# Two-layer encoder: neighbourhood attention, dilated attention and SwiGLU feed-forward

A Trainium2 kernel in Tile, and a series of changes to it. Each change is traced through the code, then its result is given.

The kernel keeps the transposed activations in `rx` as a high and a low `F32R` part, and `mm3` forms each step of a projection from three matmuls on those parts and the like parts of the weights. Neighbourhood attention and then dilated attention run over eight head pairs: scores go to `s` banks, softmax runs on VectorE, ScalarE and GpSimd, transposes go to `t` banks, and the value products collect in one `o` bank. In `gate_up` each of 22 feed-forward blocks uses one PSUM bank, whose left and right 256 columns hold the terms of a Strassen-like scheme; `first(f)` runs two blocks ahead of `rest(f)`. SBUF arenas are cut into slots by `ring`, which only cycles through fixed slices. Tile derives the semaphores from the accesses in code order, and it orders accesses to one PSUM bank of a tile among themselves.

## The reference

~~~python
import jax, jax.numpy as jnp
from jax import lax
import numpy as np
D_MODEL = 1024
BATCH = 1
SEQ = 512
DEPTH = 2
N_HEADS = 16
HEAD_DIM = D_MODEL // N_HEADS
N_MIXERS = 2
GRID_W = 64
NA_ROWS = 8
NA_COLS = 16
DIL_GROUPS = ((128, 1), (512, 4), (2048, 16))
N_GROUPS = len(DIL_GROUPS)
BAND_BLOCK = 128
D_FF = -(-8 * D_MODEL // (3 * 256)) * 256
RMS_EPS = 1e-6
NEG_INF = -1e30
N_A_LAYERS = (DEPTH + 1) // 2
N_B_LAYERS = DEPTH // 2
kernel_name = "hybrid_natten_dilated_encoder"
def rms_norm(x, g):
    xf = x.astype(jnp.float32)
    y = xf * lax.rsqrt(jnp.mean(xf * xf, axis=-1, keepdims=True) + RMS_EPS)
    return (y * g.astype(jnp.float32)).astype(x.dtype)
def alibi_slopes(n):
    return 2.0 ** (-8.0 * jnp.arange(1, n + 1, dtype=jnp.float32) / n)
def swiglu(x, w_gate, w_up, w_down):
    return (jax.nn.silu(x @ w_gate) * (x @ w_up)) @ w_down
def neighbourhood_attention(x, w_qkv, w_o, rpb):
    b, s, _ = x.shape
    rows = s // GRID_W
    kh = min(NA_ROWS, rows)
    qkv = (x @ w_qkv).reshape(b, rows, GRID_W, 3, N_HEADS, HEAD_DIM)
    q, k, v = (jnp.transpose(qkv[:, :, :, i], (0, 3, 1, 2, 4)) for i in range(3))
    q = q * HEAD_DIM ** -0.5
    col = jnp.arange(GRID_W)
    col_start = jnp.clip(col - NA_COLS // 2, 0, GRID_W - NA_COLS)
    col_mask = (col[None, :] >= col_start[:, None]) & (col[None, :] < col_start[:, None] + NA_COLS)
    col_idx = jnp.clip(col[None, :] - col[:, None] + NA_COLS - 1, 0, 2 * NA_COLS - 2)
    rpb_cols = rpb.astype(jnp.float32)[:, :, col_idx]
    def row_block(i):
        rs = jnp.clip(i - kh // 2, 0, rows - kh)
        qi = lax.dynamic_index_in_dim(q, i, axis=2, keepdims=False)
        kr = lax.dynamic_slice_in_dim(k, rs, kh, axis=2)
        vr = lax.dynamic_slice_in_dim(v, rs, kh, axis=2)
        bias = lax.dynamic_slice_in_dim(rpb_cols, rs - i + NA_ROWS - 1, kh, axis=1)
        sc = jnp.einsum('bhqd,bhrkd->bhqrk', qi, kr).astype(jnp.float32)
        sc = sc + jnp.transpose(bias, (0, 2, 1, 3))[None]
        sc = jnp.where(col_mask[:, None, :], sc, NEG_INF)
        p = jax.nn.softmax(sc.reshape(b, N_HEADS, GRID_W, kh * GRID_W), axis=-1).reshape(sc.shape)
        return jnp.einsum('bhqrk,bhrkd->bhqd', p.astype(vr.dtype), vr)
    o = lax.map(row_block, jnp.arange(rows))
    o = jnp.transpose(o, (1, 0, 3, 2, 4)).reshape(b, s, D_MODEL)
    return o @ w_o
def banded_attention(q, k, v, radius, slope_dist):
    n, h, l, dh = q.shape
    nb = -(-l // BAND_BLOCK)
    lp = nb * BAND_BLOCK
    qb = jnp.pad(q, ((0, 0), (0, 0), (0, lp - l), (0, 0))).reshape(n, h, nb, BAND_BLOCK, dh)
    def key_blocks(t):
        tp = jnp.pad(t, ((0, 0), (0, 0), (radius, lp - l + BAND_BLOCK - radius), (0, 0)))
        tp = tp.reshape(n, h, nb + 1, BAND_BLOCK, dh)
        return jnp.concatenate([tp[:, :, :-1], tp[:, :, 1:]], axis=3)
    kb, vb = key_blocks(k), key_blocks(v)
    qi = jnp.arange(lp).reshape(nb, BAND_BLOCK)
    kj = jnp.arange(nb)[:, None] * BAND_BLOCK - radius + jnp.arange(2 * BAND_BLOCK)[None, :]
    dist = jnp.abs(qi[:, :, None] - kj[:, None, :])
    valid = (dist <= radius) & (kj[:, None, :] >= 0) & (kj[:, None, :] < l)
    sc = jnp.einsum('nhbqd,nhbkd->nhbqk', qb, kb).astype(jnp.float32)
    sc = sc - slope_dist[None, :, None, None, None] * dist.astype(jnp.float32)
    sc = jnp.where(valid, sc, NEG_INF)
    lse = jax.nn.logsumexp(sc, axis=-1)
    p = jnp.exp(sc - lse[..., None])
    o = jnp.einsum('nhbqk,nhbkd->nhbqd', p.astype(vb.dtype), vb)
    return o.reshape(n, h, lp, dh)[:, :, :l], lse.reshape(n, h, lp)[:, :, :l]
def dilated_attention(x, w_qkv, w_o):
    b, s, _ = x.shape
    qkv = (x @ w_qkv).reshape(b, s, N_GROUPS, 3, N_HEADS, HEAD_DIM)
    slopes = alibi_slopes(N_HEADS)
    outs, lses = [], []
    for g, (window, dil) in enumerate(DIL_GROUPS):
        radius = window // (2 * dil)
        l = s // dil
        def to_sub(t):
            t = jnp.transpose(t.reshape(b, l, dil, N_HEADS, HEAD_DIM), (0, 2, 3, 1, 4))
            return t.reshape(b * dil, N_HEADS, l, HEAD_DIM)
        q, k, v = (to_sub(qkv[:, :, g, i]) for i in range(3))
        o, lse = banded_attention(q * HEAD_DIM ** -0.5, k, v, radius, slopes * dil)
        o = jnp.transpose(o.reshape(b, dil, N_HEADS, l, HEAD_DIM), (0, 3, 1, 2, 4)).reshape(b, s, N_HEADS, HEAD_DIM)
        lse = jnp.transpose(lse.reshape(b, dil, N_HEADS, l), (0, 3, 1, 2)).reshape(b, s, N_HEADS)
        outs.append(o)
        lses.append(lse)
    alpha = jax.nn.softmax(jnp.stack(lses, axis=0), axis=0)
    o = jnp.einsum('gbsh,gbshd->bshd', alpha, jnp.stack(outs, axis=0).astype(jnp.float32)).astype(x.dtype)
    return o.reshape(b, s, D_MODEL) @ w_o
def setup_inputs(seed: int = 0) -> dict:
    key = jax.random.key(seed)
    ks = jax.random.split(key, 14)
    d = D_MODEL
    def w(k, shape, fan_in):
        return jax.random.normal(k, shape, jnp.float32) * fan_in ** -0.5
    def gain(k):
        return 1.0 + 0.02 * jax.random.normal(k, (DEPTH, d), jnp.float32)
    return {
        "x": jax.random.normal(ks[0], (BATCH, SEQ, d), jnp.float32),
        "norm_mix_pre": gain(ks[1]),
        "norm_mix_post": gain(ks[2]),
        "norm_ffn_pre": gain(ks[3]),
        "norm_ffn_post": gain(ks[4]),
        "na_w_qkv": w(ks[5], (N_A_LAYERS, d, 3 * d), d),
        "na_w_o": w(ks[6], (N_A_LAYERS, d, d), d),
        "na_rpb": 0.5 * jax.random.normal(ks[7], (N_A_LAYERS, N_HEADS, 2 * NA_ROWS - 1, 2 * NA_COLS - 1), jnp.float32),
        "dil_w_qkv": w(ks[8], (N_B_LAYERS, d, N_GROUPS * 3 * d), d),
        "dil_w_o": w(ks[9], (N_B_LAYERS, d, d), d),
        "ffn_w_gate": w(ks[10], (DEPTH, d, D_FF), d),
        "ffn_w_up": w(ks[11], (DEPTH, d, D_FF), d),
        "ffn_w_down": w(ks[12], (DEPTH, D_FF, d), D_FF),
    }
def reference(x, norm_mix_pre, norm_mix_post, norm_ffn_pre, norm_ffn_post, na_w_qkv, na_w_o, na_rpb,
              dil_w_qkv, dil_w_o, ffn_w_gate, ffn_w_up, ffn_w_down):
    for layer in range(DEPTH):
        j = layer // N_MIXERS
        h = rms_norm(x, norm_mix_pre[layer])
        if layer % N_MIXERS == 0:
            h = neighbourhood_attention(h, na_w_qkv[j], na_w_o[j], na_rpb[j])
        else:
            h = dilated_attention(h, dil_w_qkv[j], dil_w_o[j])
        x = x + rms_norm(h, norm_mix_post[layer])
        h = rms_norm(x, norm_ffn_pre[layer])
        x = x + rms_norm(swiglu(h, ffn_w_gate[layer], ffn_w_up[layer], ffn_w_down[layer]), norm_ffn_post[layer])
    return x
_drawn_inputs = setup_inputs
def setup_inputs(seed=0):
    import zlib
    import numpy as np
    out = dict(_drawn_inputs(seed))
    spreads = {}
    factors = {'norm_ffn_post': 3.418}
    for name, (base, spread) in spreads.items():
        noise = np.random.default_rng([zlib.crc32(name.encode()), seed]).standard_normal(out[name].shape)
        drawn = base * np.exp(spread * noise) if base else spread * noise
        out[name] = __import__('jax').numpy.asarray(drawn.astype(out[name].dtype))
    for name, factor in factors.items():
        out[name] = (out[name] * factor).astype(out[name].dtype)
    return out
~~~

## The kernel

This version passes the check below.

~~~python
from contextlib import ExitStack, contextmanager
from itertools import cycle
import numpy as np
import concourse.bass as bass
import concourse.tile as tile
from concourse import mybir
from concourse._compat import with_exitstack
from concourse.masks import make_identity
F32 = mybir.dt.float32
F32R = mybir.dt.float32r
AF = mybir.ActivationFunctionType
ALU = mybir.AluOpType
P = 128
SEQ = 512
D = 1024
KD = D // P
NT = SEQ // P
HEADS = 16
HD = 64
PAIRS = HEADS // 2
FT = 22
COLS = 64
ROWS = 8
EPS = 1e-6
NEG = -1e30
BIG = 3.0e38
X1A, X1B, X2B, D1, S2, S4, S3 = range(7)
BANKS = {"pp": 2, "s": 3, "t": 2, "o": 1}
SLOPES = [float(np.float32(2.0) ** np.float32(-8.0 * (h + 1) / HEADS)) for h in range(HEADS)]
@with_exitstack
def encoder_kernel(ctx: ExitStack, tc: tile.TileContext, a: dict, out: bass.AP):
    nc = tc.nc
    act, dve, pool, pe = nc.scalar, nc.vector, nc.gpsimd, nc.tensor
    cpool = ctx.enter_context(tc.tile_pool(name="cpool", bufs=1))
    wpool = ctx.enter_context(tc.tile_pool(name="wpool", bufs=5))
    psum = ctx.enter_context(tc.tile_pool(name="psum", bufs=1, space=bass.MemoryType.PSUM))
    dpool = ctx.enter_context(tc.tile_pool(name="dpool", bufs=1, space=bass.MemoryType.DRAM))
    ident = cpool.tile([P, P], F32, name="ident")
    make_identity(nc, ident)
    mhalf = cpool.tile([P, 1], F32, name="mhalf")
    dve.memset(mhalf, -0.5)
    spill = [dpool.tile([NT, P, D], F32, name=f"spill{i}") for i in range(3)]
    def bank(use, name):
        return psum.tile([P, 512], F32, tag=use, name=name, bufs=BANKS[use])
    rx = cpool.tile([P, 14 * D], F32R, name="rx")
    @contextmanager
    def arena(name, n, side="left", dtype=F32):
        with tc.tile_pool(name=f"p_{name}", bufs=1, side=side) as pool_:
            yield pool_.tile([P, n], dtype, name=name)
    def ring(mem, start, n, bufs):
        return cycle([mem[:, start + i * n:start + (i + 1) * n] for i in range(bufs)])
    def small(name, n=1):
        return cpool.tile([P, n], F32, tag=f"small{n}", name=name, bufs=16)
    def load(src, name):
        raw = wpool.tile([P, D], F32, tag="raw", name=f"r_{name}", bufs=3)
        nc.sync.dma_start(raw, src)
        return raw
    def split(h, l, src):
        act.activation(h, src, AF.Copy)
        dve.tensor_sub(l, src, h.bitcast(F32))
        return h, l
    def wslot(name):
        return tuple(wpool.tile([P, D], F32R, tag=f"w{i}", name=f"{i}_{name}") for i in "hl")
    def unit(src, name, hl=None):
        return split(*(hl or wslot(name)), load(src, name))
    def mm3(o, s, m, start, stop):
        i = pe.matmul(o, s[0], m[1], start=start, stop=False, skip_group_check=True)
        pe.matmul(o, s[1], m[0], start=False, stop=False, skip_group_check=True)
        pe.matmul(o, s[0], m[0], start=False, stop=stop, skip_group_check=True)
        return i
    def after(i, j):
        tc.add_manual_dep(i.ins, j.ins.name,
                          mybir.DependencyInfo(mybir.DependencyClass.NoSync, mybir.DependencyReason.DATA),
                          reason="start flag")
    def both(hl, *ix):
        return hl[0][ix], hl[1][ix]
    ALL = slice(None)
    def proj(o, u, x):
        for k in range(KD):
            mm3(o, both(u, ALL, slice(k * P, (k + 1) * P)), both(x, ALL, k, ALL), k == 0, k == KD - 1)
    def gain(g, row):
        nc.gpsimd.dma_start(g, bass.AP(tensor=row.tensor, offset=row.offset, ap=[[0, P], [1, D]]))
        return g
    def rstd_of(m0, m1, name):
        v = small(f"v_{name}")
        if m1 is None:
            dve.tensor_scalar(v, m0, EPS, None, op0=ALU.add)
        else:
            dve.tensor_scalar(v, m0, m1, EPS, op0=ALU.add, op1=ALU.add)
        r = small(f"rs_{name}")
        pool.tensor_tensor(r, v, mhalf, op=ALU.pow)
        return r
    def prenorm(h, x, g, name):
        m = small(f"m_{name}")
        act.activation(h, x, AF.Square, scale=1.0 / 32.0, accum_out=m)
        r = rstd_of(m, None, name)
        dve.scalar_tensor_tensor(h, x, r, g, op0=ALU.mult, op1=ALU.mult)
        return h
    def transposed(dst, src, name):
        p = bank("t", f"tr_{name}")
        for k in range(4):
            pe.transpose(p[:, k * P:(k + 1) * P], src[:, k * P:(k + 1) * P], ident)
        p3 = p.rearrange("p (k t) -> p k t", k=4)
        act.activation(dst[0], p3, AF.Copy)
        dve.tensor_sub(dst[1], p3, dst[0].bitcast(F32))
    def transposed_all(x, h, t, name):
        for hf in range(2):
            transposed(both(x, ALL, slice(4 * hf, 4 * hf + 4), slice(t * P, (t + 1) * P)),
                       h[:, hf * 512:hf * 512 + 512], f"{name}_{hf}")
    def postnorm(sq, y, g, x, name):
        m0, m1 = small(f"ym0_{name}"), small(f"ym1_{name}")
        act.activation(sq[:, :512], y[0], AF.Square, scale=1.0 / 32.0, accum_out=m0)
        act.activation(sq[:, 512:], y[1], AF.Square, scale=1.0 / 32.0, accum_out=m1)
        r = rstd_of(m0, m1, "y" + name)
        for hf in range(2):
            s = slice(hf * 512, hf * 512 + 512)
            dve.scalar_tensor_tensor(sq[:, s], y[hf], r, g[:, s], op0=ALU.mult, op1=ALU.mult)
        dve.tensor_add(x, x, sq)
    def v_quarter(vt, units, name, x):
        u = [unit(units[kk], f"{name}{kk}") for kk in range(2)]
        vt = vt.rearrange("p (t c) -> p t c", t=NT)
        for t2 in range(2):
            p = bank("pp", f"vp_{name}_{t2}")
            for tt in range(2):
                t = 2 * t2 + tt
                for k in range(KD):
                    mm3(p[:, tt * 256:(tt + 1) * 256], both(x, ALL, k, slice(t * P, (t + 1) * P)),
                        both(u[k // 4], ALL, slice((k % 4) * 256, (k % 4 + 1) * 256)),
                        k == 0, k == KD - 1)
            act.activation(vt[:, 2 * t2:2 * t2 + 2, :], p.rearrange("p (t c) -> p t c", t=2), AF.Copy)
        return vt
    def proj_unit(src, name, x):
        u = unit(src, name)
        p = bank("pp", f"pp_{name}")
        proj(p, u, x)
        return p
    def split_q(qt, p, wrap=0):
        qt = qt.rearrange("p (h t) -> p h t", h=2)
        q = qt[:, :, wrap:]
        act.activation(q[0:64, 0], p[0:64], AF.Copy, scale=0.125)
        act.activation(q[64:128, 1], p[64:128], AF.Copy, scale=0.125)
        dve.scalar_tensor_tensor(q[64:128, 0], p[0:64], 0.125, q[0:64, 0].bitcast(F32),
                                 op0=ALU.mult, op1=ALU.subtract)
        dve.scalar_tensor_tensor(q[0:64, 1], p[64:128], 0.125, q[64:128, 1].bitcast(F32),
                                 op0=ALU.mult, op1=ALU.subtract)
        if wrap:
            pool.tensor_copy(qt[:, :, 0:wrap], qt[:, :, SEQ:].bitcast(F32))
        return qt
    def split_k(k, kl, p):
        k = k.rearrange("p (h t) -> p h t", h=2)
        act.activation(k[0:64, 0], p[0:64], AF.Copy)
        act.activation(k[64:128, 1], p[64:128], AF.Copy)
        dve.tensor_copy(k[64:128, 0], p[0:64])
        dve.tensor_copy(k[0:64, 1], p[64:128])
        dve.tensor_sub(kl[0:64], p[0:64], k[0:64, 0].bitcast(F32))
        dve.tensor_sub(kl[64:128], p[64:128], k[64:128, 1].bitcast(F32))
        return k, kl
    def score3(o, q, kd, kl, hd, qs, ks):
        r = slice(64 * hd, 64 * hd + 64)
        pe.matmul(o, q[(ALL, hd) + qs], kd[(ALL, hd) + ks], start=True, stop=False)
        pe.matmul(o, q[(r, hd) + qs], kl[(r,) + ks], start=False, stop=True)
    def out_proj(w, rv, layer, src, us, rings, gains):
        rbig, rhn, rcomb = rings
        g1 = gain(gains[0], a["g_mix_post"][layer])
        g2 = gain(gains[1], a["g_ffn_pre"][layer])
        us = [unit(w[k], f"wo{k}_{layer}", us[k - 5] if k > 4 else None) for k in range(KD)]
        hs = {}
        for t in range(NT):
            nm = f"o{layer}_{t}"
            y = [bank(("pp", "s")[t % 2], f"y{nm}_{hf}") for hf in range(2)]
            for k in range(KD):
                for hf in range(2):
                    mm3(y[hf], both(rv[k], ALL, slice(t * P, (t + 1) * P)),
                        both(us[k], ALL, slice(hf * 512, hf * 512 + 512)), k == 0, k == KD - 1)
            x, hs[t] = next(rbig), next(rhn)
            nc.gpsimd.dma_start(x, src[t])
            postnorm(hs[t], y, g1, x, nm)
            nc.gpsimd.dma_start(spill[2 * layer][t], x)
            prenorm(hs[t], x, g2, nm)
            def put(i, v):
                transposed(both(xs[i], ALL, ALL, slice(t % 2 * P, t % 2 * P + P)), v, f"{nm}_{i}")
            ha, hb = hs[t][:, :512], hs[t][:, 512:]
            if t < 2:
                put(X1A, ha)
                put(X1B, hb)
            else:
                h1a, h1b = hs[t - 2][:, :512], hs[t - 2][:, 512:]
                d1, s2, s4, s3 = (next(rcomb) for _ in range(4))
                pool.tensor_sub(d1, ha, hb)
                put(D1, d1)
                pool.tensor_sub(s2, d1, h1a)
                put(S2, s2)
                pool.tensor_add(s4, s2, h1b)
                put(S4, s4)
                pool.tensor_sub(s3, h1a, ha)
                put(S3, s3)
                put(X2B, hb)
    def gate_up(layer, xs, hid, fg, dm):
        wg, wu = a["wg"], a["wu"]
        ru_, t_ = ring(fg, 0, D, 3), ring(fg, 3 * D, D, 2)
        g_, u_, p5_ = ring(fg, 5 * D, 512, 3), ring(fg, 6 * D + 512, 512, 2), ring(fg, 7 * D + 512, 256, 2)
        dh, dl = ring(dm, 0, 512, 2), ring(dm, D, 512, 2)
        rg, ru, wa, b, g = {}, {}, {}, {}, {}
        def prod(o, w, c, i, start):
            i_ = []
            for k in range(4):
                i_.append(mm3(o, both(w, ALL, slice(c * 512 + k * P, c * 512 + k * P + P)),
                    both(xs[i], ALL, k, ALL), start and k == 0, k == 3))
            return i_[0]
        def first(f):
            rg[f], ru[f] = load(wg[layer, f], f"g{layer}_{f}"), next(ru_)
            nc.sync.dma_start(ru[f], wu[layer, f])
            wa[f] = split(*wslot(f"a{layer}_{f}"), rg[f])
            b[f] = bank(("pp", "s")[f % 2], f"gu{layer}_{f}")
            g[f] = next(g_)
            p1 = prod(b[f][:, :256], wa[f], 0, X1A, True)
            after(prod(b[f][:, 256:], wa[f], 1, X1B, False), p1)
            act.activation(g[f][:, :256], b[f][:, 256:], AF.Copy)
            dve.tensor_add(g[f][:, :256], g[f][:, :256], b[f][:, :256])
            dve.memset(b[f][:, 256:], 0.0)
        def rest(f):
            t12, t34 = next(t_), next(t_)
            pool.tensor_add(t12[:, :512], rg[f][:, :512], ru[f][:, :512])
            dve.tensor_add(t12[:, 512:], t12[:, :512], ru[f][:, 512:])
            w12 = split(*wslot(f"b{layer}_{f}"), t12)
            w22 = split(next(dh), next(dl), ru[f][:, 512:])
            pool.tensor_add(t34[:, :512], ru[f][:, :512], ru[f][:, 512:])
            dve.tensor_add(t34[:, 512:], t12[:, 512:], rg[f][:, 512:])
            w34 = split(*wslot(f"c{layer}_{f}"), t34)
            left, right = b[f][:, :256], b[f][:, 256:]
            u, p5 = next(u_), next(p5_)
            prod(right, w12, 0, D1, False)
            act.activation(p5, right, AF.Copy)
            prod(left, w12, 1, S2, False)
            prod(right, w22, 0, S4, False)
            act.activation(u[:, :256], right, AF.Copy)
            dve.tensor_sub(u[:, :256], u[:, :256], left)
            prod(left, w34, 0, S3, False)
            dve.tensor_sub(u[:, 256:], p5, left)
            prod(left, w34, 1, X2B, False)
            act.activation(g[f][:, :256], g[f][:, :256], AF.Silu)
            act.activation(g[f][:, 256:], left, AF.Silu)
            dve.tensor_mul(hid[f], g[f], u)
        ahead = 2
        for f in range(FT + ahead):
            if f < FT:
                first(f)
            if f >= ahead:
                rest(f - ahead)
    def down(layer, hid, hl_, rings, gains):
        rbig, rhn = rings
        gp = gain(gains[0], a["g_ffn_post"][layer])
        if layer == 0:
            gn = gain(gains[1], a["g_mix_pre"][1])
        use = ("t", "t", "pp", "pp", "s", "s", "s", "o")
        y = [[bank(use[2 * t + hf], f"yd{layer}_{t}_{hf}") for hf in range(2)] for t in range(NT)]
        tail = 4
        def operands(f):
            hl = next(hl_)
            return split(hl[:, :512], hl[:, 512:], hid[f]), unit(a["wd"][layer, f], f"d{layer}_{f}")
        def dmm(t, f, h, ud):
            for hf in range(2):
                mm3(y[t][hf], both(h, ALL, slice(t * P, (t + 1) * P)),
                    both(ud, ALL, slice(hf * 512, hf * 512 + 512)), f == 0, f == FT - 1)
        for f in range(FT - tail):
            h, ud = operands(f)
            for t in range(NT):
                dmm(t, f, h, ud)
        ops = [operands(f) for f in range(FT - tail, FT)]
        for t in range(NT):
            for f in range(FT - tail, FT):
                dmm(t, f, *ops[f - FT + tail])
            xt, h = next(rbig), next(rhn)
            nc.gpsimd.dma_start(xt, spill[2 * layer][t])
            postnorm(h, y[t], gp, xt, f"d{layer}_{t}")
            if layer == 1:
                nc.sync.dma_start(out[t], xt)
            else:
                nc.gpsimd.dma_start(spill[1][t], xt)
                transposed_all(x, prenorm(h, xt, gn, f"n{layer}_{t}"), t, f"n{layer}_{t}")
    x = tuple(rx[:, i * 4 * D:(i + 1) * 4 * D].rearrange("p (k t) -> p k t", k=KD) for i in range(2))
    xs = [tuple(rx[:, (2 * i + j) * D:(2 * i + j + 1) * D].rearrange("p (k t) -> p k t", k=4) for j in range(2))
          for i in range(7)]
    spare = 8 * D
    def rv_of(mem):
        return [tuple(mem[:, (2 * i + j) * 512:(2 * i + j + 1) * 512] for j in range(2)) for i in range(KD)]
    def mix_out(layer, w, rv, src):
        with arena(f"ep{layer}", 10 * D, "right") as ep:
            with arena(f"op{layer}", 6 * D, dtype=F32R) as op:
                us = [(op[:, 2 * i * D:(2 * i + 1) * D], op[:, (2 * i + 1) * D:(2 * i + 2) * D]) for i in range(3)]
                out_proj(w, rv, layer, src, us, (ring(ep, 0, D, 3), ring(ep, 3 * D, D, 4), ring(ep, 7 * D, 512, 2)),
                         (ep[:, 8 * D:9 * D], ep[:, 9 * D:10 * D]))
    def ffn(layer):
        with arena(f"hid{layer}", FT * 512, "right") as hm:
            hid = [hm[:, f * 512:(f + 1) * 512] for f in range(FT)]
            with arena(f"fg{layer}", 8 * D) as fg, arena(f"dm{layer}", 2 * D, dtype=F32R) as dm:
                gate_up(layer, xs, hid, fg, dm)
            with arena(f"ed{layer}", 8 * D) as ed:
                down(layer, hid, ring(rx, spare, D, 5), (ring(ed, 0, D, 3), ring(ed, 3 * D, D, 3)),
                     (ed[:, 6 * D:7 * D], ed[:, 7 * D:8 * D]))
    with arena("ea", 7 * D) as ea:
        rbig, rhn = ring(ea, 0, D, 3), ring(ea, 3 * D, D, 3)
        g0 = gain(ea[:, 6 * D:], a["g_mix_pre"][0])
        for t in range(NT):
            xt = next(rbig)
            nc.sync.dma_start(xt, a["x_cols"][t])
            transposed_all(x, prenorm(next(rhn), xt, g0, f"a{t}"), t, f"a{t}")
    stack = ExitStack()
    rv = rv_of(stack.enter_context(arena("rv0", 8 * D, dtype=F32R)))
    inner = ExitStack()
    ap = inner.enter_context(arena("ap0", 4 * D + 6784, "right"))
    bias_, p_, pt_ = ring(ap, 4 * D, 384, 3), ring(ap, 4 * D + 1152, 512, 4), ring(ap, 4 * D + 3200, 896, 4)
    q_, k_, kl_ = ring(rx, spare, 1152, 2), ring(rx, spare + 2304, D, 2), ring(rx, spare + 4352, 512, 2)
    vq = [v_quarter(ap[:, qd * D:(qd + 1) * D], a["na_v"][qd], f"n{qd}", x) for qd in range(4)]
    for j in range(PAIRS):
        q = split_q(next(q_), proj_unit(a["na_qk"][j], f"nq{j}", x), 64)
        kd, kl = split_k(next(k_), next(kl_), proj_unit(a["na_qk"][8 + j], f"nk{j}", x))
        o = bank("o", f"o0_{j}")
        pts = []
        for hd in range(2):
            h = 2 * j + hd
            bt = next(bias_)
            nc.gpsimd.dma_start(bt, a["na_bias"][h])
            pr = [next(p_) for i in range(2)]
            mn = small(f"mn0_{h}", 4)
            sm = small(f"sm0_{h}", 4)
            rc = small(f"rc0_{h}", 4)
            sb = [bank("s", f"s0_{h}_{i}") for i in range(2)]
            kw = kd[:, hd].rearrange("p (b t) -> p b t", b=4)[:, 0:4:3, :]
            kwl = kl[64 * hd:64 * hd + 64].rearrange("p (b t) -> p b t", b=4)[:, 0:4:3, :]
            pe.matmul(sb[0][:, 0:256], q[:, hd, 0:P], kw, start=True, stop=False)
            pe.matmul(sb[0][:, 0:256], q[64 * hd:64 * hd + 64, hd, 0:P], kwl, start=False, stop=True)
            for i in range(3):
                dst = sb[(i + 1) // 2][:, ((i + 1) % 2) * 256:((i + 1) % 2) * 256 + 256]
                score3(dst, q, kd, kl, hd, (slice(P + P * i, 2 * P + P * i),), (slice(P * i, P * i + 256),))
            for e in range(2):
                r = slice(64 * e, 64 * e + 64)
                dve.tensor_tensor_reduce(pr[0][r, 0:128], sb[0][r, 128 - 128 * e:256 - 128 * e], bt[r, 256:384],
                                         -1.0, BIG, ALU.add, ALU.min, mn[r, 0:1])
            views = [pr[0][:, 0:128], pr[0][:, 128:384], pr[1][:, 0:256], pr[1][:, 256:512]]
            for i in range(3):
                src = sb[(i + 1) // 2][:, ((i + 1) % 2) * 256:((i + 1) % 2) * 256 + 256]
                dve.tensor_tensor_reduce(views[i + 1], src, bt[:, 0:256], -1.0, BIG, ALU.add, ALU.min,
                                         mn[:, i + 1:i + 2])
            for i in range(4):
                act.activation(views[i], views[i], AF.Exp, bias=mn[:, i:i + 1], scale=-1.0,
                               accum_out=sm[:, i:i + 1])
            dve.reciprocal(rc, sm)
            for i in range(4):
                pool.tensor_scalar(views[i], views[i], rc[:, i:i + 1], 1.0, op0=ALU.mult, op1=ALU.mult)
            ta, tb = bank("t", f"ta0_{h}"), bank("t", f"tb0_{h}")
            eT = views[0]
            pe.transpose(ta[:, 0:64], eT[64:128, :], ident[64:128, 64:128])
            pe.transpose(ta[:, 64:192], views[1][:, 0:128], ident)
            pe.transpose(ta[:, 192:320], views[1][:, 128:256], ident)
            pe.transpose(ta[:, 320:448], views[2][:, 0:128], ident)
            pe.transpose(tb[:, 0:128], views[2][:, 128:256], ident)
            pe.transpose(tb[:, 128:256], views[3][:, 0:128], ident)
            pe.transpose(tb[:, 256:384], views[3][:, 128:256], ident)
            pe.transpose(tb[:, 384:448], eT[0:64, :], ident[0:64, 0:64])
            pt = next(pt_)
            act.activation(pt[:, 0:448], ta[:, 0:448], AF.Copy)
            dve.tensor_copy(pt[:, 448:896], tb[:, 0:448])
            pts.append(pt)
        for n, (kt, q0, p0, nq) in enumerate(((0, 0, 0, 192), (1, 64, 192, 256), (2, 192, 448, 256),
                                              (3, 320, 704, 192))):
            for hd in range(2):
                c = (2 * j + hd) % 4 * 64
                pe.matmul(o[64 * hd:64 * hd + 64, q0:q0 + nq],
                          vq[j // 2][:, kt, c:c + 64], pts[hd][:, p0:p0 + nq],
                          start=n == 0, stop=n == 3, skip_group_check=True)
        o4 = o.rearrange("p (m r i) -> p m r i", r=4, i=ROWS)
        rh, rl = (v.rearrange("p (r m i) -> p m r i", r=4, i=ROWS) for v in rv[j])
        act.activation(rh, o4, AF.Copy)
        dve.tensor_sub(rl, o4, rh.bitcast(F32))
    inner.close()
    mix_out(0, a["na_o"], rv, a["x_cls"])
    stack.close()
    ffn(0)
    rv = rv_of(stack.enter_context(arena("rv1", 8 * D, dtype=F32R)))
    ap = inner.enter_context(arena("ap1", 16512, "right"))
    v_, f_ = ring(ap, 0, D, 4), ring(ap, 4 * D, 512, 4)
    pt_, p_ = ring(ap, 6 * D, 1536, 3), ring(ap, 6 * D + 4608, 768, 3)
    bias_, dist = ring(ap, 6 * D + 6912, 1152, 2), ap[:, 6 * D + 9216:]
    q_, k_, kl_ = ring(rx, spare, D, 2), ring(rx, spare + 2 * D, D, 2), ring(rx, spare + 4 * D, 512, 2)
    nc.gpsimd.dma_start(dist, a["dist"])
    for qd in range(4):
        vg = [v_quarter(next(v_), a["dil_v"][g, qd], f"d{g}_{qd}", x) for g in range(3)]
        for j in (2 * qd, 2 * qd + 1):
            q0 = split_q(next(q_), proj_unit(a["dil_qk"][0, 0, j], f"dq0_{j}", x))
            kd, kl = split_k(next(k_), next(kl_), proj_unit(a["dil_qk"][0, 1, j], f"dk0_{j}", x))
            qf, kf = [], []
            for g in (1, 2):
                qf.append(next(f_))
                act.activation(qf[-1], proj_unit(a["dil_qk"][g, 0, j], f"dq{g}_{j}", x), AF.Copy, scale=0.125)
                kf.append(next(f_))
                dve.tensor_copy(kf[-1], proj_unit(a["dil_qk"][g, 1, j], f"dk{g}_{j}", x))
            o = bank("o", f"o1_{j}")
            bts = []
            for hd in range(2):
                bt = next(bias_)
                pool.tensor_scalar(bt, dist, SLOPES[2 * j + hd], 1.0, op0=ALU.mult, op1=ALU.mult)
                bts.append(bt)
            for hf in range(2):
                pts = []
                for hd in range(2):
                    h = 2 * j + hd
                    bt = bts[hd]
                    rw = slice(64 * hd, 64 * hd + 64)
                    pt = next(pt_).rearrange("p (k c t) -> p k c t", k=6, c=2)
                    pts.append(pt)
                    for c2 in range(2):
                        c = 2 * hf + c2
                        cs = slice(c * P, (c + 1) * P)
                        nm = f"{h}_{c}"
                        s1, s2 = bank("s", f"s1_{nm}"), bank("s", f"s2_{nm}")
                        score3(s1, q0, kd, kl, hd, (cs,), (ALL,))
                        for g in range(2):
                            pe.matmul(s2[:, g * P:(g + 1) * P], qf[g][rw, cs], kf[g][rw, cs],
                                      start=True, stop=True)
                        pr = next(p_)
                        ma, mb, sm, rc = (small(f"{n}_{nm}") for n in ("ma", "mb", "sm", "rc"))
                        dve.tensor_tensor_reduce(pr[:, :512], s1, bt[:, (3 - c) * P:(7 - c) * P], -1.0, BIG,
                                                 ALU.add, ALU.min, ma)
                        dve.tensor_tensor_reduce(pr[:, 512:], s2[:, :256], bt[:, 896:], -1.0, ma,
                                                 ALU.add, ALU.min, mb)
                        act.activation(pr, pr, AF.Exp, bias=mb, scale=-1.0, accum_out=sm)
                        dve.reciprocal(rc, sm)
                        pool.tensor_scalar(pr, pr, rc, 1.0, op0=ALU.mult, op1=ALU.mult)
                        ta, tb = bank("t", f"ta1_{nm}"), bank("t", f"tb1_{nm}")
                        for k in range(4):
                            pe.transpose(ta[:, k * P:(k + 1) * P], pr[:, k * P:(k + 1) * P], ident)
                        for k in range(2):
                            pe.transpose(tb[:, k * P:(k + 1) * P], pr[:, (4 + k) * P:(5 + k) * P], ident)
                        act.activation(pt[:, 0:4, c2, :], ta.rearrange("p (k t) -> p k t", k=4), AF.Copy)
                        dve.tensor_copy(pt[:, 4:6, c2, :], tb[:, :256].rearrange("p (k t) -> p k t", k=2))
                vs = [slice((2 * j + hd) % 4 * 64, (2 * j + hd) % 4 * 64 + 64) for hd in range(2)]
                rs = [slice(64 * hd, 64 * hd + 64) for hd in range(2)]
                for k in range(4):
                    for hd in range(2):
                        pe.matmul(o[rs[hd], hf * 256:hf * 256 + 256], vg[0][:, k, vs[hd]], pts[hd][:, k],
                                  start=hf == 0 and k == 0, stop=False, skip_group_check=True)
                for c2 in range(2):
                    c = 2 * hf + c2
                    for g in (1, 2):
                        for hd in range(2):
                            pe.matmul(o[rs[hd], c * P:(c + 1) * P], vg[g][:, c, vs[hd]], pts[hd][:, 3 + g, c2],
                                      start=False, stop=hf == 1 and c2 == 1 and g == 2, skip_group_check=True)
            act.activation(rv[j][0], o, AF.Copy)
            dve.tensor_sub(rv[j][1], o, rv[j][0].bitcast(F32))
    inner.close()
    mix_out(1, a["dil_o"], rv, spill[1])
    stack.close()
    ffn(1)
def _blocks(w, cols):
    n = w.shape[1] // cols
    return w.reshape(KD, P, n, cols).transpose(2, 1, 0, 3).reshape(n, P, KD * cols)
def _v_units(w):
    return w.reshape(2, 4, P, 4, 256).transpose(3, 0, 2, 1, 4).reshape(4, 2, P, D)
def _na_bias(rpb):
    pad = np.concatenate([rpb, np.full((HEADS, 15, 1), NEG, rpb.dtype)], axis=2)
    cq, i = np.divmod(np.arange(P), ROWS)
    cc, r = np.divmod(np.arange(256), ROWS)
    ri = r[None] - i[:, None] + 7
    rel = cc[None] - cq[:, None]
    inner = pad[:, ri, np.where((rel >= 0) & (rel < 16), rel + 7, 31)]
    cc, r = np.divmod(np.arange(P), ROWS)
    ri = r[None] - i[:, None] + 7
    edge = pad[:, ri, cc[None] - (cq % 8)[:, None] + np.where(cq < 8, 7, 15)[:, None]]
    return np.concatenate([inner, edge], axis=2)
def _dist():
    m, i = np.divmod(np.arange(P), ROWS)
    d = 64 * (i[:, None] - i[None]) + 4 * (m[:, None] - m[None])
    blocks = []
    for e in range(7):
        s = np.abs(d + 3 - e)
        blocks.append(np.where(s <= 64, -s, NEG))
    s = np.abs(d)
    blocks.append(np.where(s <= 256, -s, NEG))
    blocks.append(np.where(s % 16 == 0, -s, NEG))
    return np.concatenate(blocks, axis=1).astype(np.float32)
def kernel(x, norm_mix_pre, norm_mix_post, norm_ffn_pre, norm_ffn_post, na_w_qkv, na_w_o, na_rpb,
           dil_w_qkv, dil_w_o, ffn_w_gate, ffn_w_up, ffn_w_down):
    import concourse.bacc as bacc
    from concourse.bass_utils import run_bass_kernel_spmd
    x = np.asarray(x)[0]
    na_w, dil_w = np.asarray(na_w_qkv)[0], np.asarray(dil_w_qkv)[0]
    dq = dil_w.reshape(D, 3, 3, D)
    arrays = {
        "x_cols": x.reshape(ROWS, COLS, D).transpose(1, 0, 2).reshape(NT, P, D),
        "x_cls": x.reshape(ROWS, 16, 4, D).transpose(2, 1, 0, 3).reshape(NT, P, D),
        "g_mix_pre": norm_mix_pre,
        "g_mix_post": norm_mix_post,
        "g_ffn_pre": norm_ffn_pre,
        "g_ffn_post": norm_ffn_post,
        "na_qk": _blocks(na_w[:, :2 * D], P),
        "na_v": _v_units(na_w[:, 2 * D:]),
        "na_o": np.asarray(na_w_o)[0].reshape(KD, P, D),
        "na_bias": _na_bias(np.asarray(na_rpb)[0]),
        "dil_qk": np.stack([np.stack([_blocks(dq[:, g, i], P) for i in range(2)]) for g in range(3)]),
        "dil_v": np.stack([_v_units(dq[:, g, 2]) for g in range(3)]),
        "dil_o": np.asarray(dil_w_o)[0].reshape(KD, P, D),
        "dist": _dist(),
        "wg": np.stack([_blocks(w, P) for w in np.asarray(ffn_w_gate)]),
        "wu": np.stack([_blocks(w, P) for w in np.asarray(ffn_w_up)]),
        "wd": np.asarray(ffn_w_down).reshape(2, FT, P, D),
    }
    arrays = {n: np.ascontiguousarray(v) for n, v in arrays.items()}
    nc = bacc.Bacc("TRN2", target_bir_lowering=False, num_devices=1)
    aps = {n: nc.dram_tensor(n, v.shape, mybir.dt.from_np(v.dtype), kind="ExternalInput").ap()
           for n, v in arrays.items()}
    out = nc.dram_tensor("out", (NT, P, D), F32, kind="ExternalOutput").ap()
    with tile.TileContext(nc, schedule_with_timeline_sim=True) as tc:
        encoder_kernel(tc, aps, out)
    r = run_bass_kernel_spmd(nc, [arrays], core_ids=[0])
    y = r.results[0]["out"]
    return np.ascontiguousarray(y.reshape(4, 16, ROWS, D).transpose(2, 1, 0, 3).reshape(1, SEQ, D))
~~~

## The check

Each version is built for the chip and then run in the instruction-level simulator with its race detector on. The run must end, and the outputs must be finite and agree with the reference within bounds. A version can fail by a data race (a PSUM bank conflict among them), a semaphore race, a deadlock, NaN or inf, wrong values, a read of memory that it has not written, or a refusal by the build. The simulator fills memory that was never written with NaN and refuses most reads of bytes that still belong to an earlier tile. Tile gives a tile its slot at its first write; tiles of one tag take their slots in the order in which the code first writes them, while other ready work may be reordered; a deadlock over slots is found when the kernel is built.

## Change 1, to the kernel above

~~~diff
--- before.py
+++ after.py
@@ -124,9 +124,11 @@
             for tt in range(2):
                 t = 2 * t2 + tt
                 for k in range(KD):
-                    mm3(p[:, tt * 256:(tt + 1) * 256], both(x, ALL, k, slice(t * P, (t + 1) * P)),
+                    i = mm3(p[:, tt * 256:(tt + 1) * 256], both(x, ALL, k, slice(t * P, (t + 1) * P)),
                         both(u[k // 4], ALL, slice((k % 4) * 256, (k % 4 + 1) * 256)),
-                        k == 0, k == KD - 1)
+                        tt == k == 0, k == KD - 1)
+                    if k == 0:
+                        i0 = i if tt == 0 else after(i, i0)
             act.activation(vt[:, 2 * t2:2 * t2 + 2, :], p.rearrange("p (t c) -> p t c", t=2), AF.Copy)
         return vt
     def proj_unit(src, name, x):
~~~

In `v_quarter` the start flag now goes only to the first matmul of each bank, and the second half's first matmul is tied behind it with `after`. Two things are to be checked: whether the columns `256:512` of `p` have their written bits clear when the `tt == 1` group begins, and whether `after(i, i0)` orders that group behind the started matmul of the same bank.

`p` is a `[P, 512]` fp32 tile, 2 KiB per partition, so both halves lie in one bank. `tt == k == 0` is true only for `tt` 0 and `k` 0, and `mm3` passes `start` to the first of its three matmuls. The Trainium skill, page "PSUM — Partial Sum Buffer", states that a start clears the written bits of the whole bank on the quadrants written; 128 stationary columns cover all four. Columns `256:512` are therefore clear when the `tt` 1 group begins. Its first matmul overwrites, its other 23 add, and no second start disturbs columns `0:256`.

`mm3` returns its first matmul. At `tt` 0 that is the started one, kept in `i0`; at `tt` 1 `after(i, i0)` makes `i` the later instruction. The call returns `None` into `i0`, but the next `t2` pass reassigns it at `tt` 0 before any use. The remaining 23 matmuls write the same columns as `i` and follow it, and the ACT copy reads `p` after both groups.

Verdict: it passes the check.

Result: the version passed the check.

## Change 2, to the kernel above

~~~diff
--- before.py
+++ after.py
@@ -362,8 +362,9 @@
             act.activation(pt[:, 0:448], ta[:, 0:448], AF.Copy)
             dve.tensor_copy(pt[:, 448:896], tb[:, 0:448])
             pts.append(pt)
-        for n, (kt, q0, p0, nq) in enumerate(((0, 0, 0, 192), (1, 64, 192, 256), (2, 192, 448, 256),
-                                              (3, 320, 704, 192))):
+        for n, (kt, q0, p0, nq, new) in enumerate(((0, 0, 0, 192, True), (3, 320, 704, 192, True),
+                                                   (1, 192, 320, 128, True), (1, 64, 192, 128, False),
+                                                   (2, 192, 448, 256, False))):
             for hd in range(2):
                 c = (2 * j + hd) % 4 * 64
                 pe.matmul(o[64 * hd:64 * hd + 64, q0:q0 + nq],
~~~

The neighbourhood attention's value products into `o` are split and reordered into five steps, with an unpacked `new` field and unchanged `start` and `stop` expressions. Two things are to be checked: whether the `kt` 3 and first `kt` 1 matmuls, on columns disjoint from step 0, run after its start has cleared the bits, and whether each `p0` slice of `pts` matches its `kt` and `q0`.

`o` is one 2 KiB bank. Step 0 writes columns `0:192` with `start=n == 0`, once for partitions `0:64` and once for `64:128`, so each head's start clears the bits of the whole bank on its own two quadrants. Step 1 (`kt` 3) writes `320:512` and step 2 (`kt` 1) writes `192:320`, both disjoint from step 0. All five steps address the same bank of one tile, and Tile keeps such accesses in code order, so both find clear bits and overwrite whatever the bank held. Step 3 adds `64:192` onto `kt` 0; step 4 adds `192:448` onto `kt` 1 and `kt` 3.

In `pt`, columns `192:320` are keys of tile 1 for queries `64:192`, and `320:448` are the same keys for queries `192:320`. These match `(1, 64, 192, 128, False)` and `(1, 192, 320, 128, True)`. `kt` 2 and `kt` 3 keep their `p0`, `q0` and widths, so every query column receives the same terms. `stop=n == 3` now falls before the last step, but the stop flag has no effect on the bits.

Verdict: it passes the check.

Result: the version passed the check.

## Change 3, to the kernel above

~~~diff
--- before.py
+++ after.py
@@ -213,8 +213,8 @@
             wa[f] = split(*wslot(f"a{layer}_{f}"), rg[f])
             b[f] = bank(("pp", "s")[f % 2], f"gu{layer}_{f}")
             g[f] = next(g_)
-            p1 = prod(b[f][:, :256], wa[f], 0, X1A, True)
-            after(prod(b[f][:, 256:], wa[f], 1, X1B, False), p1)
+            prod(b[f][:, :256], wa[f], 0, X1A, True)
+            prod(b[f][:, 256:], wa[f], 1, X1B, False)
             act.activation(g[f][:, :256], b[f][:, 256:], AF.Copy)
             dve.tensor_add(g[f][:, :256], g[f][:, :256], b[f][:, :256])
             dve.memset(b[f][:, 256:], 0.0)
~~~

In `first`, the manual ordering edge from the X1A product to the X1B product is removed. Two things are to be checked: whether the unstarted X1B matmuls on `b[f][:, 256:]` still run after the X1A matmul that carries the start flag for that bank, and whether the D1 product, which carries no start, meets zeros in that half after the `dve.memset`.

The X1A product writes `b[f][:, :256]` and the X1B product `b[f][:, 256:]`, two disjoint halves of one 2 KiB bank. Only X1A's first matmul carries a start. Both products belong to the tile `b[f]`, and Tile orders accesses to one bank of a tile as the code writes them, whether or not the columns meet. The Trainium skill, page "TensorE: Matmul & The Clock Gate", adds that matmuls start and complete in program order. The start therefore clears all 512 columns before X1B begins, and X1B's first matmul overwrites.

ACT copies the right half into `g[f]`, `dve.tensor_add` reads the left half, and `dve.memset(b[f][:, 256:], 0.0)` then writes the right half. D1 in `rest(f)` writes the same columns later in the code, so it waits for the memset. A VectorE write leaves the written bits alone: X1B set them, so D1 adds to 0.0 and gives D1. With no start there, the left half's bits also stay set, and S2 adds to X1A.

Verdict: it passes the check.

Result: the version passed the check.

## Change 4, on top of change 2

~~~diff
--- before.py
+++ after.py
@@ -198,26 +198,23 @@
     def gate_up(layer, xs, hid, fg, dm):
         wg, wu = a["wg"], a["wu"]
         ru_, t_ = ring(fg, 0, D, 3), ring(fg, 3 * D, D, 2)
-        g_, u_, p5_ = ring(fg, 5 * D, 512, 3), ring(fg, 6 * D + 512, 512, 2), ring(fg, 7 * D + 512, 256, 2)
+        g_, u_, p5_ = ring(fg, 5 * D, 512, 2), ring(fg, 6 * D, 512, 2), ring(fg, 7 * D, 256, 2)
         dh, dl = ring(dm, 0, 512, 2), ring(dm, D, 512, 2)
         rg, ru, wa, b, g = {}, {}, {}, {}, {}
         def prod(o, w, c, i, start):
-            i_ = []
             for k in range(4):
-                i_.append(mm3(o, both(w, ALL, slice(c * 512 + k * P, c * 512 + k * P + P)),
-                    both(xs[i], ALL, k, ALL), start and k == 0, k == 3))
-            return i_[0]
+                mm3(o, both(w, ALL, slice(c * 512 + k * P, c * 512 + k * P + P)),
+                    both(xs[i], ALL, k, ALL), start and k == 0, k == 3)
         def first(f):
             rg[f], ru[f] = load(wg[layer, f], f"g{layer}_{f}"), next(ru_)
             nc.sync.dma_start(ru[f], wu[layer, f])
             wa[f] = split(*wslot(f"a{layer}_{f}"), rg[f])
             b[f] = bank(("pp", "s")[f % 2], f"gu{layer}_{f}")
             g[f] = next(g_)
-            p1 = prod(b[f][:, :256], wa[f], 0, X1A, True)
-            after(prod(b[f][:, 256:], wa[f], 1, X1B, False), p1)
-            act.activation(g[f][:, :256], b[f][:, 256:], AF.Copy)
-            dve.tensor_add(g[f][:, :256], g[f][:, :256], b[f][:, :256])
-            dve.memset(b[f][:, 256:], 0.0)
+            prod(b[f][:, :256], wa[f], 0, X1A, True)
+            prod(b[f][:, 256:], wa[f], 1, X1B, True)
+            act.activation(g[f][:, :256], b[f][:, :256], AF.Copy)
+            dve.tensor_add(g[f][:, :256], g[f][:, :256], b[f][:, 256:])
         def rest(f):
             t12, t34 = next(t_), next(t_)
             pool.tensor_add(t12[:, :512], rg[f][:, :512], ru[f][:, :512])
@@ -229,7 +226,7 @@
             w34 = split(*wslot(f"c{layer}_{f}"), t34)
             left, right = b[f][:, :256], b[f][:, 256:]
             u, p5 = next(u_), next(p5_)
-            prod(right, w12, 0, D1, False)
+            prod(right, w12, 0, D1, True)
             act.activation(p5, right, AF.Copy)
             prod(left, w12, 1, S2, False)
             prod(right, w22, 0, S4, False)
@@ -293,7 +290,7 @@
     def ffn(layer):
         with arena(f"hid{layer}", FT * 512, "right") as hm:
             hid = [hm[:, f * 512:(f + 1) * 512] for f in range(FT)]
-            with arena(f"fg{layer}", 8 * D) as fg, arena(f"dm{layer}", 2 * D, dtype=F32R) as dm:
+            with arena(f"fg{layer}", 7 * D + 512) as fg, arena(f"dm{layer}", 2 * D, dtype=F32R) as dm:
                 gate_up(layer, xs, hid, fg, dm)
             with arena(f"ed{layer}", 8 * D) as ed:
                 down(layer, hid, ring(rx, spare, D, 5), (ring(ed, 0, D, 3), ring(ed, 3 * D, D, 3)),
@@ -369,7 +366,7 @@
                 c = (2 * j + hd) % 4 * 64
                 pe.matmul(o[64 * hd:64 * hd + 64, q0:q0 + nq],
                           vq[j // 2][:, kt, c:c + 64], pts[hd][:, p0:p0 + nq],
-                          start=n == 0, stop=n == 3, skip_group_check=True)
+                          start=new, stop=n == 4, skip_group_check=True)
         o4 = o.rearrange("p (m r i) -> p m r i", r=4, i=ROWS)
         rh, rl = (v.rearrange("p (r m i) -> p m r i", r=4, i=ROWS) for v in rv[j])
         act.activation(rh, o4, AF.Copy)
~~~

Start flags are added to the X1B and D1 products and, through `new`, to steps 1 and 2 into `o`; the memset and `after` call go, and `g_` shrinks to two slots. Two things are to be checked: whether the left half of `b[f]` keeps its written bits until the S2 product adds to X1A, and whether `g[f]` survives in `g_` until `rest(f)` reads it.

Both halves of `b[f]` share one 2 KiB bank, and a start clears the bits of all 512 columns on the quadrants written, here all four. X1A sets the left bits; the X1B start clears them again, and so does the D1 start. `prod(left, w12, 1, S2, False)` then meets clear bits, so its first matmul overwrites the X1A product instead of adding to it.

`g_` is now `ring(fg, 5 * D, 512, 2)`, and with `ahead = 2` the loop runs `first(0)`, `first(1)`, `first(2)`, `rest(0)`. `next(g_)` gives `g[2]` the slot of `g[0]`, so `rest(0)` takes the gate of block 2.

A third fault acts earlier, since `mix_out` and `ffn(0)` follow the attention loop. In `o`, `start=new` is true at steps 0, 1 and 2, and each start clears the whole bank on its head's quadrants. Step 3 overwrites `kt` 0 in `64:192`, and step 4 overwrites `kt` 3 in `320:448`. The values are wrong before `gate_up` adds its own errors.

Verdict: it gives wrong values.

Result: the version gave wrong values.

~~~text
output 0 (1, 512, 1024): relative error 1.207e+00 (under 2e-2 is asked for); farthest at (0, 189, 806): -12.132293701171875 for 18.986690521240234
~~~

## Change 5, on top of change 3

~~~diff
--- before.py
+++ after.py
@@ -64,14 +64,9 @@
     def unit(src, name, hl=None):
         return split(*(hl or wslot(name)), load(src, name))
     def mm3(o, s, m, start, stop):
-        i = pe.matmul(o, s[0], m[1], start=start, stop=False, skip_group_check=True)
+        pe.matmul(o, s[0], m[1], start=start, stop=False, skip_group_check=True)
         pe.matmul(o, s[1], m[0], start=False, stop=False, skip_group_check=True)
         pe.matmul(o, s[0], m[0], start=False, stop=stop, skip_group_check=True)
-        return i
-    def after(i, j):
-        tc.add_manual_dep(i.ins, j.ins.name,
-                          mybir.DependencyInfo(mybir.DependencyClass.NoSync, mybir.DependencyReason.DATA),
-                          reason="start flag")
     def both(hl, *ix):
         return hl[0][ix], hl[1][ix]
     ALL = slice(None)
@@ -198,15 +193,13 @@
     def gate_up(layer, xs, hid, fg, dm):
         wg, wu = a["wg"], a["wu"]
         ru_, t_ = ring(fg, 0, D, 3), ring(fg, 3 * D, D, 2)
-        g_, u_, p5_ = ring(fg, 5 * D, 512, 3), ring(fg, 6 * D + 512, 512, 2), ring(fg, 7 * D + 512, 256, 2)
+        g_, u_, p5_ = ring(fg, 5 * D, 512, 2), ring(fg, 6 * D, 512, 2), ring(fg, 7 * D, 256, 2)
         dh, dl = ring(dm, 0, 512, 2), ring(dm, D, 512, 2)
         rg, ru, wa, b, g = {}, {}, {}, {}, {}
         def prod(o, w, c, i, start):
-            i_ = []
             for k in range(4):
-                i_.append(mm3(o, both(w, ALL, slice(c * 512 + k * P, c * 512 + k * P + P)),
-                    both(xs[i], ALL, k, ALL), start and k == 0, k == 3))
-            return i_[0]
+                mm3(o, both(w, ALL, slice(c * 512 + k * P, c * 512 + k * P + P)),
+                    both(xs[i], ALL, k, ALL), start and k == 0, k == 3)
         def first(f):
             rg[f], ru[f] = load(wg[layer, f], f"g{layer}_{f}"), next(ru_)
             nc.sync.dma_start(ru[f], wu[layer, f])
@@ -293,7 +286,7 @@
     def ffn(layer):
         with arena(f"hid{layer}", FT * 512, "right") as hm:
             hid = [hm[:, f * 512:(f + 1) * 512] for f in range(FT)]
-            with arena(f"fg{layer}", 8 * D) as fg, arena(f"dm{layer}", 2 * D, dtype=F32R) as dm:
+            with arena(f"fg{layer}", 7 * D + 512) as fg, arena(f"dm{layer}", 2 * D, dtype=F32R) as dm:
                 gate_up(layer, xs, hid, fg, dm)
             with arena(f"ed{layer}", 8 * D) as ed:
                 down(layer, hid, ring(rx, spare, D, 5), (ring(ed, 0, D, 3), ring(ed, 3 * D, D, 3)),
~~~

The unused `after` helper and matmul return values are removed, `g_` goes from three slots to two, and `u_`, `p5_` and the `fg` arena are repacked. Two things are to be checked: whether the ring regions stay disjoint and inside the `7 * D + 512` columns of `fg`, and whether two `g_` slots hold every `g[f]` from `first(f)` to `rest(f)` with `ahead = 2`.

With `D` at 1024, `ru_` covers columns 0 to 3072, `t_` 3072 to 5120, `g_` 5120 to 6144, `u_` 6144 to 7168 and `p5_` 7168 to 7680. The arena has `7 * D + 512`, which is 7680 columns, so the regions are disjoint and fit. The version it starts from calls `after` nowhere and uses no return value of `prod`, so those removals change no instruction.

The loop calls `first(f)` and then `rest(f - ahead)` with `ahead = 2`, so before `rest(0)` it has run `first(0)`, `first(1)` and `first(2)`. Three gate tiles are live, and `g_` has two slots: `g[2]` is the same slice as `g[0]`. `first(2)` writes its X1A plus X1B sum there, in code order ahead of `rest(0)`, and Tile preserves that order.

`rest(0)` then applies `AF.Silu` to block 2's gate and multiplies it by block 0's `u`. Blocks 0 to 19 all take the gate of block `f + 2`; blocks 20 and 21 take a gate already passed through Silu once. Columns `0:256` of every `hid[f]` are wrong.

Verdict: it gives wrong values.

Result: the version gave wrong values.

~~~text
output 0 (1, 512, 1024): relative error 9.110e-01 (under 2e-2 is asked for); farthest at (0, 440, 86): -13.22536563873291 for 16.072345733642578
~~~

## Change 6, to the kernel above

~~~diff
--- before.py
+++ after.py
@@ -229,7 +229,7 @@
             w34 = split(*wslot(f"c{layer}_{f}"), t34)
             left, right = b[f][:, :256], b[f][:, 256:]
             u, p5 = next(u_), next(p5_)
-            prod(right, w12, 0, D1, False)
+            prod(right, w12, 0, D1, True)
             act.activation(p5, right, AF.Copy)
             prod(left, w12, 1, S2, False)
             prod(right, w22, 0, S4, False)
~~~

In `rest`, the D1 product into the right half of `b[f]` now begins with the start flag set. Two things are to be checked: whether the left half's written bits are still set when the S2 product must add to the X1A product held there, and whether the right half holds the D1 product with its bits set when the S4 product adds to it.

`left` and `right` are columns `0:256` and `256:512` of `b[f]`, one 2 KiB bank. After `first(f)` the left half holds the X1A product with its bits set, and the right half holds zeros. D1's first matmul now carries a start and writes 128 partitions. The Trainium skill, page "PSUM — Partial Sum Buffer", states that such a start clears the bits, not the data, of the whole bank on the quadrants written, and that an unstarted matmul overwrites where the bit is clear. The left bits are therefore clear when `prod(left, w12, 1, S2, False)` arrives. Its first matmul overwrites X1A, and its other 11 add only S2 terms.

In the right half the started D1 matmul sets the bits of `256:512` again, and D1's remaining matmuls add. `prod(right, w22, 0, S4, False)` finds them set and adds, so `right` holds D1 plus S4 as intended.

The loss stays in `left`. `u[:, :256]`, `u[:, 256:]` and the Silu into `g[f][:, 256:]` all read it, so in both layers every `hid[f]` is built from a `left` that lacks the X1A term.

Verdict: it gives wrong values.

Result: the version gave wrong values.

~~~text
output 0 (1, 512, 1024): relative error 9.898e-01 (under 2e-2 is asked for); farthest at (0, 272, 348): -15.98687744140625 for 8.059831619262695
~~~
